# A change to a kernel

A Trainium2 kernel in Tile for eight cores. Each change is traced through the code before it is run; then its result is given, and at the end why.

## The inputs

From the reference program:

~~~python
D_MODEL = 2048
BATCH = 1
SEQ = 1024
DEPTH = 1
MIX_WIDTH = D_MODEL
LRU_WIDTH = MIX_WIDTH // 2
LRU_BLOCKS = 8
LRU_BLOCK_DIM = LRU_WIDTH // LRU_BLOCKS
CONV_WIDTH = 4
LRU_C = 8.0
ATT_WIDTH = MIX_WIDTH - LRU_WIDTH
ATT_HEADS = 8
HEAD_DIM = ATT_WIDTH // ATT_HEADS
KV_LATENT = 256
IDX_HEADS = 16
IDX_DIM = 64
INDEX_TOPK = 256
Q_BLOCK = 128
REL_BUCKETS = 32
REL_MAX_DIST = 128
EPS = 1e-6
IN_SIZES = (
    LRU_WIDTH,
    LRU_WIDTH,
    ATT_HEADS * HEAD_DIM,
    KV_LATENT,
    ATT_WIDTH,
    IDX_HEADS * IDX_DIM,
    IDX_DIM,
    IDX_HEADS,
)
IN_COLS = sum(IN_SIZES)
IN_SPLITS = tuple(int(v) for v in np.cumsum(IN_SIZES)[:-1])
kernel_name = "hymba_rglru_dsa_hybrid"
_drawn_inputs = setup_float32
def setup_float32(seed: int = 0) -> dict:
    key = jax.random.key(0)
    ks = jax.random.split(key, 20)
    f32 = jnp.float32
    nrm = lambda k, shape, scale: jax.random.normal(k, shape, f32) * scale
    a0 = jax.random.uniform(ks[9], (DEPTH, LRU_WIDTH), f32, 0.9, 0.999)
    s0 = a0 ** (1.0 / LRU_C)
    lam = jnp.log(s0) - jnp.log1p(-s0)
    return {
        "x": nrm(ks[0], (BATCH, SEQ, D_MODEL), 1.0),
        "norm_g": 1.0 + nrm(ks[1], (DEPTH, D_MODEL), 0.02),
        "w_in": nrm(ks[2], (DEPTH, D_MODEL, IN_COLS), D_MODEL ** -0.5),
        "conv_w": nrm(ks[3], (DEPTH, CONV_WIDTH, LRU_WIDTH), CONV_WIDTH ** -0.5),
        "conv_b": nrm(ks[4], (DEPTH, LRU_WIDTH), 0.01),
        "lru_wa": nrm(ks[5], (DEPTH, LRU_BLOCKS, LRU_BLOCK_DIM, LRU_BLOCK_DIM), LRU_BLOCK_DIM ** -0.5),
        "lru_ba": nrm(ks[6], (DEPTH, LRU_WIDTH), 0.01),
        "lru_wx": nrm(ks[7], (DEPTH, LRU_BLOCKS, LRU_BLOCK_DIM, LRU_BLOCK_DIM), LRU_BLOCK_DIM ** -0.5),
        "lru_bx": nrm(ks[8], (DEPTH, LRU_WIDTH), 0.01),
        "lru_lambda": lam,
        "ckv_norm_g": 1.0 + nrm(ks[10], (DEPTH, KV_LATENT), 0.02),
        "idx_k_norm_g": 1.0 + nrm(ks[11], (DEPTH, IDX_DIM), 0.02),
        "idx_k_norm_b": nrm(ks[12], (DEPTH, IDX_DIM), 0.01),
        "w_uk": nrm(ks[13], (DEPTH, ATT_HEADS, HEAD_DIM, KV_LATENT), HEAD_DIM ** -0.5),
        "w_uv": nrm(ks[14], (DEPTH, ATT_HEADS, KV_LATENT, HEAD_DIM), KV_LATENT ** -0.5),
        "w_out": nrm(ks[15], (DEPTH, MIX_WIDTH, D_MODEL), MIX_WIDTH ** -0.5),
        "rel_bias": nrm(ks[16], (REL_BUCKETS, ATT_HEADS), 0.5),
        "final_norm_g": 1.0 + nrm(ks[17], (D_MODEL,), 0.02),
    }
def setup_float32(seed=0):
    import zlib
    import numpy as np
    out = dict(_drawn_inputs(seed))
    spreads = {}
    factors = {'norm_g': 4.841,
     'conv_b': 10.77,
     'lru_ba': 64.0,
     'lru_bx': 64.0,
     'ckv_norm_g': 8.0,
     'idx_k_norm_g': 8.0,
     'idx_k_norm_b': 8.0,
     'final_norm_g': 8.002}
    for name, (base, spread) in spreads.items():
        noise = np.random.default_rng([zlib.crc32(name.encode()), seed]).standard_normal(out[name].shape)
        drawn = base * np.exp(spread * noise) if base else spread * noise
        out[name] = __import__('jax').numpy.asarray(drawn.astype(out[name].dtype))
    for name, factor in factors.items():
        out[name] = (out[name] * factor).astype(out[name].dtype)
    return out
def setup_inputs():
    return {k: jnp.asarray(v).astype(jnp.bfloat16) for k, v in setup_float32(0).items()}
~~~

## The kernel

This version passes the check below.

~~~python
import math
from contextlib import ExitStack
import ml_dtypes
import numpy as np
import concourse.bass as bass
from concourse.replica_groups import get_cc_xor_peer_info
from concourse import mybir
F32 = mybir.dt.float32
BF = mybir.dt.bfloat16
H16 = mybir.dt.float16
A = mybir.AluOpType
ACT = mybir.ActivationFunctionType
NEG = -1.0e30
EPS = 1e-6
S, D, K16 = 1024, 2048, 16
TOPK = 256
PLAN = ((1, 1), (2, 0), (2, 0), (2, 1), (1, 1), (2, 1))
NS2 = 4
NS4 = 6
SHARD = ("core_a", "core_b", "hbm")
def input_shard_spec():
    return {
        "conv_w": (None, None, SHARD),
        "conv_b": (None, SHARD),
        "lru_wa": (None, SHARD, None, None),
        "lru_ba": (None, SHARD),
        "lru_wx": (None, SHARD, None, None),
        "lru_bx": (None, SHARD),
        "lru_lambda": (None, SHARD),
    }
def _t5_bucket(dist):
    n = np.maximum(dist, 0)
    nf = np.maximum(n, 1).astype(np.float32)
    large = 16 + (np.log(nf / np.float32(16)) / np.float32(math.log(8.0)) * np.float32(16)).astype(np.int32)
    return np.where(n < 16, n, np.minimum(large, 31))
def _tables():
    bf = ml_dtypes.bfloat16
    i = np.arange(128)
    tbl = np.zeros((15, 128, 128), np.float32)
    for dlt in range(15):
        dd = dlt - 7
        tbl[dlt] = np.where(8 * (127 - i[None, :]) + dd <= 8 * i[:, None], 0.0, NEG)
    m = np.arange(256)
    oh = np.zeros((32, 15, 256), np.float32)
    for dlt in range(15):
        b = _t5_bucket(8 * (m - 127) - (dlt - 7))
        oh[b, dlt, m] = 1.0
    st = np.zeros((8, 128, 16), np.float32)
    for j in range(8):
        n = (8 * i + j + 1).astype(np.float64)
        st[j, :, 0] = 1.0 / n
        st[j, :, 1] = -np.sqrt(np.maximum(TOPK - 1, 0) / np.maximum(n - TOPK + 1, 1)) - 1e-3
        st[j, :, 2] = np.sqrt(np.maximum(n - TOPK, 0) / TOPK) + 1e-3
        st[j, :, 3] = np.where(n <= TOPK, -1.0e29, 0.0)
    st[:, :, 4:7] = (st[:, :, 2:3] - st[:, :, 1:2]) / 3
    st[:, :, 8:11] = np.arange(1, 4)
    st[:, :, 12:16] = 1024.5 - 2 * TOPK
    st[:, :, 12] = 1024.5 - TOPK
    return tbl.astype(bf), oh.reshape(32, 15 * 256).astype(bf), st
def kernel(tc, ins, outs, dbg=None):
    nc = tc.nc
    pid = nc.partition_id()
    G = [list(range(8))]
    x, w_in = ins["x"][0], ins["w_in"][0]
    out = outs[0][0]
    tbl_np, oh_np, st_np = _tables()
    tbl_d = nc.inline_tensor(tbl_np, name="c_tbl")
    oh_d = nc.inline_tensor(oh_np, name="c_oh")
    st_d = nc.inline_tensor(st_np, name="c_st")
    id_d = nc.inline_tensor(np.eye(128, dtype=np.float32), name="c_id")
    fl_d = nc.inline_tensor(np.ascontiguousarray(np.eye(128, dtype=np.float32)[::-1]), name="c_fl")
    v_d = nc.dram_tensor("v_bias", [8, 8, 256], BF)
    def dump(name, ap):
        if dbg is not None and name in dbg:
            nc.sync.dma_start(out=dbg[name][:, :], in_=ap)
    with ExitStack() as es:
        P = es.enter_context(tc.tile_pool(name="sb", bufs=1))
        PS = es.enter_context(tc.psum_pool(name="ps", bufs=1))
        def t(shape, dt, name, tag=None, bufs=1):
            return P.tile(shape, dt, name=name, tag=tag or name, bufs=bufs)
        def big(name):
            return PS.tile([128, 1024], F32, name=name, tag="big", bufs=2)
        def small(name, shape=(128, 512), dt=F32):
            return PS.tile(list(shape), dt, name=name, tag="small", bufs=4)
        V, AC, PO, TE = nc.vector, nc.scalar, nc.gpsimd, nc.tensor
        xT = t([128, K16, S], BF, "xT", tag="bigA")
        wv = w_in.rearrange("(k p) c -> p k c", p=128)
        x_own = t([128, D], BF, "x_own")
        idf = t([128, 128], F32, "idf")
        flf = t([128, 128], F32, "flf")
        flh = t([128, 128], H16, "flh")
        flb = t([128, 128], BF, "flb")
        g16 = t([16, 128], BF, "g16")
        rows8 = t([8, 128], BF, "rows8")
        cb = t([128, 8, 128], BF, "cb")
        st = t([128, 16], F32, "st")
        oh = t([32, 2048], BF, "oh", tag="acc")
        relb = t([32, 8], BF, "relb")
        gck = t([128, 256], BF, "gck")
        gik = t([128, 2, 64], BF, "gik")
        bik = t([128, 2, 64], BF, "bik")
        wax = t([128, 2, 128], BF, "wax")
        w_uk = t([128, 8, 256], BF, "w_uk")
        w_uv = t([128, 8, 2, 128], BF, "w_uv")
        k_src = t([128, 256], BF, "k_src")
        k_all = t([128, 8, 256], BF, "k_all")
        rr_src = t([128, 128], F32, "rr_src")
        rr_il = t([128, 8, 128], F32, "rr_all")
        qi_src = t([128, 8, 2, 128], BF, "qi_src", tag="qix", bufs=2)
        qi_all = t([128, 8, 2, 128], BF, "qi_all", tag="qix", bufs=2)
        c_src = t([128, 512], H16, "c_src")
        c_all = t([128, 8, 512], H16, "c_all")
        q_src = t([128, 8, 128], H16, "q_src", tag="s2", bufs=NS2)
        q_all = t([128, 8, 128], H16, "q_all")
        gb_src = t([128, 8, 128], H16, "gb_src", tag="s2", bufs=NS2)
        gb_all = t([128, 8, 128], H16, "gb_all")
        ya_src = t([128, 8, 128], H16, "ya_src", tag="s2", bufs=NS2)
        ya_all = t([128, 8, 128], H16, "ya_all")
        idh = t([128, 128], H16, "idh")
        idb = t([128, 128], BF, "idb")
        ones = t([128, 128], F32, "ones")
        nhalf = t([128, 2], F32, "nhalf")
        phalf = t([128, 1], F32, "phalf")
        gT = t([128, 16], F32, "gT")
        lru_s = t([128, 8], F32, "lru_s")
        hba = t([128, 2], F32, "hba")
        sp4 = t([128, 1], F32, "sp4")
        nsp4 = t([128, 1], F32, "nsp4")
        Wlo = t([128, K16, 208], BF, "Wlo", tag="Wlo")
        junk = t([128, D], BF, "junk", tag="o4")
        wA = [t([128, 4, 464], BF, f"wA{c}", tag="s4w", bufs=16) for c in range(4)]
        W16 = [t([128, 4, 464], H16, f"W16_{c}", tag="s4w", bufs=16) for c in range(4)]
        wB = [t([128, K16, 128], BF, f"wB{n}", tag="s4w", bufs=16) for n in range(4)]
        xg = xT[:].bitcast(H16)
        SY = nc.sync
        E = mybir.EngineType
        with tc.manual_schedule(engines={E.PE, E.DVE, E.Activation, E.Pool, E.SP}):
            PO.dma_start(out=g16[:], in_=ins["norm_g"][0].rearrange("(k p) -> k p", p=128))
            PO.dma_start(out=idf[:], in_=id_d[:, :])
            PO.dma_start(out=flf[:], in_=fl_d[:, :])
            PO.dma_start(out=rows8[0:4, :], in_=ins["conv_w"][0])
            PO.dma_start(out=rows8[4:5, :], in_=ins["conv_b"][:, :])
            PO.dma_start(out=rows8[5:6, :], in_=ins["lru_ba"][:, :])
            PO.dma_start(out=rows8[6:7, :], in_=ins["lru_bx"][:, :])
            PO.dma_start(out=rows8[7:8, :], in_=ins["lru_lambda"][:, :])
            def load_xT(k):
                SY.dma_start_transpose(out=xT[:, k, :], in_=x[:, k * 128:(k + 1) * 128])
            for c in range(4):
                ks = slice(4 * c, 4 * c + 4)
                SY.dma_start(out=wA[c][:, :, 0:128], in_=wv[:, ks, bass.ds(pid * 128 + 4352, 128)])
                load_xT(4 * c)
                SY.dma_start(out=wA[c][:, :, 128:208], in_=wv[:, ks, 5376:5456])
                SY.dma_start(out=wA[c][:, :, 208:464], in_=wv[:, ks, 3072:3328])
                for k in range(4 * c + 1, 4 * c + 4):
                    if k == 14:
                        SY.dma_start(out=x_own[:], in_=x.rearrange("(i j) d -> i j d", j=8)[:, bass.ds(pid, 1), :].rearrange("i j d -> i (j d)"))
                    load_xT(k)
            SY.dma_start(out=gck[:], in_=ins["ckv_norm_g"][0].partition_broadcast(128))
            for a in range(2):
                SY.dma_start(out=gik[:, a, :], in_=ins["idx_k_norm_g"][0].partition_broadcast(128))
                SY.dma_start(out=bik[:, a, :], in_=ins["idx_k_norm_b"][0].partition_broadcast(128))
            PO.dma_start(out=st[:], in_=st_d[bass.ds(pid, 1), :, :].rearrange("j q c -> q (j c)"))
            PO.dma_start(out=relb[:], in_=ins["rel_bias"][:, :])
            wcol = lambda n: wv[:, :, bass.ds(pid * 128 + (2048, 0, 1024, 3328)[n], 128)]
            for k in range(0, K16, 8):
                SY.dma_start(out=wB[1][:, k:k + 8, :], in_=wcol(1)[:, k:k + 8, :])
            SY.dma_start(out=cb[:], in_=tbl_d[bass.ds(7 - pid, 8), :, :].rearrange("r q i -> q r i"))
            SY.dma_start(out=oh[:], in_=oh_d[:, bass.ds((7 - pid) * 256, 2048)])
            SY.dma_start(out=wB[2][:], in_=wcol(2))
            V.memset(ones[:], 1.0)
            V.memset(nhalf[:], -0.5)
            V.memset(phalf[:], 0.5)
            V.tensor_copy(idb[:], idf[:])
            pg = small("pg", (128, 16), BF)
            TE.transpose(pg[:], g16[:], idb[0:16, 0:16])
            V.tensor_copy(gT[:], pg[:])
            V.tensor_copy(idh[:], idf[:])
            V.tensor_copy(flh[:], flf[:])
            V.tensor_copy(flb[:], flf[:])
            p_qi = big("p_qi")
            p_sh = small("p_sh")
            def scale_x(k):
                V.tensor_scalar(xg[:, k, :], xT[:, k, :], gT[:, k:k + 1], None, A.mult)
            for k in range(K16):
                w = wA[k // 4]
                wk, w16, wl = w[:, k % 4, :], W16[k // 4][:, k % 4, :], Wlo[:, k, :]
                V.tensor_scalar(w16, wk, gT[:, k:k + 1], None, A.mult)
                V.scalar_tensor_tensor(wl, wk[:, 0:208], gT[:, k:k + 1], w16[:, 0:208], A.mult, A.subtract)
                if k >= 3:
                    scale_x(k - 3)
                if k == 6:
                    pr8 = small("pr8", (128, 8), BF)
                    TE.transpose(pr8[:], rows8[:], idb[0:8, 0:8])
                    V.tensor_copy(lru_s[:], pr8[:])
                    V.tensor_scalar(hba[:], lru_s[:, 5:7], 0.5, None, A.mult)
                    AC.activation(sp4[:], lru_s[:, 7:8], ACT.Softplus, scale=-1.0)
                    V.tensor_scalar(sp4[:], sp4[:], 4.0, None, A.mult)
                    V.tensor_scalar(nsp4[:], sp4[:], -1.0, None, A.mult)
                own = xT[:, k, bass.ds(pid, 128, step=8)]
                TE.matmul(p_sh[:, 0:336], lhsT=own, rhs=w16[:, 128:464], start=(k == 0), stop=False)
                TE.matmul(p_sh[:, 0:80], lhsT=own, rhs=wl[:, 128:208], start=False, stop=(k == K16 - 1))
                for h in range(2):
                    ts = slice(512 * h, 512 * h + 512)
                    TE.matmul(p_qi[:, ts], lhsT=w16[:, 0:128], rhs=xT[:, k, ts], start=(k == 0), stop=False)
                for h in range(2):
                    ts = slice(512 * h, 512 * h + 512)
                    TE.matmul(p_qi[:, ts], lhsT=wl[:, 0:128], rhs=xT[:, k, ts], start=False, stop=(k == K16 - 1))
            recv = (k_all, qi_all, c_all, q_all, gb_all, ya_all, rr_il)
            for d in recv:
                PO.tensor_copy(d[:].rearrange("p r f -> p (r f)")[:, 0:16] if len(d.shape) == 3 else d[:, 0, 0, 0:16], xT[:, :, 0])
            cc_cm = tc.collective(replica_groups=G, shared_outs=[d[:] for d in recv], sems=7)
            cc = cc_cm.__enter__()
            def proj_part(n, ps, k0, k1):
                for k in range(k0, k1):
                    for h in range(2):
                        TE.matmul(ps[:, 512 * h:512 * h + 512], lhsT=wB[n][:, k, :], rhs=xg[:, k, 512 * h:512 * h + 512],
                                  start=(k == 0), stop=(k == K16 - 1))
            ssx = t([128, 2], F32, "ssx")
            emsx = t([128, 1], F32, "emsx")
            pw = t([128, 2], F32, "pw")
            dg = t([128, 128], F32, "dg")
            bst = t([128, 6], F32, "bst")
            bag = t([128, 2], F32, "bag")
            kr = t([128, 2], F32, "kr")
            kn = t([128, 2, 64], F32, "kn")
            knb = t([128, 2, 128], BF, "knb")
            cst = t([128, 2], F32, "cst")
            V.scalar_tensor_tensor(junk[:, 1024:2048], x_own[:, 1024:2048], 1.0, x_own[:, 1024:2048], A.mult, A.mult, accum_out=ssx[:, 1:2])
            AC.activation(junk[:, 0:1024], x_own[:, 0:1024], ACT.Square, accum_out=ssx[:, 0:1])
            qiv = [p_qi[:, 512 * h:512 * h + 512].rearrange("p (i s) -> p s i", s=8) for h in range(2)]
            AC.copy(qi_src[:, :, 0, 0:64], qiv[0])
            AC.copy(qi_src[:, :, 0, 64:128], qiv[1])
            V.tensor_scalar(ssx[:, 0:1], ssx[:, 0:1], ssx[:, 1:2], 1.0 / D, A.add, A.mult)
            V.tensor_scalar(emsx[:], ssx[:, 0:1], EPS, EPS, A.add, A.mult)
            V.bn_stats(bst[:], p_sh[:, 0:64])
            V.bn_aggr(bag[:], bst[:])
            V.tensor_scalar(kr[:, 0:1], bag[:, 1:2], emsx[:], None, A.add)
            PO.tensor_tensor(kr[:, 1:2], kr[:, 0:1], nhalf[:, 0:1], A.pow)
            V.tensor_scalar(pw[:, 0:1], ssx[:, 0:1], EPS, None, A.add)
            V.tensor_tensor(qi_src[:, :, 1, 0:64], qiv[0], qi_src[:, :, 0, 0:64], A.subtract)
            p_xa = big("p_xa")
            proj_part(1, p_xa, 0, 4)
            for a in range(2):
                V.tensor_scalar(kn[:, a, :], p_sh[:, 0:64], bag[:, 0:1], kr[:, 1:2], A.subtract, A.mult)
            AC.activation(junk[:, 0:256], p_sh[:, 80:336], ACT.Square, accum_out=cst[:, 0:1])
            V.tensor_tensor(kn[:], kn[:], gik[:], A.mult)
            V.tensor_tensor(kn[:], kn[:], bik[:], A.add)
            knf = kn[:].rearrange("p a b -> p (a b)")
            V.tensor_copy(knb[:, 0, :], knf)
            V.tensor_tensor(knb[:, 1, :], knf, knb[:, 0, :], A.subtract)
            p_kT = small("p_kT", (128, 256))
            for a in range(2):
                TE.matmul(p_kT[:, 128 * a:128 * a + 128], lhsT=knb[:, a, :], rhs=flb[:], start=True, stop=True)
            V.tensor_tensor(qi_src[:, :, 1, 64:128], qiv[1], qi_src[:, :, 0, 64:128], A.subtract)
            V.tensor_copy(k_src[:], p_kT[:])
            inc = cc.remote_dma_broadcast_einops(k_all[:], k_src[:], remote_sem=cc.sems[0], repeat="R p f -> S p R f")
            cc.wait_inc(cc.sems[0], inc, acquire=[k_all[:]])
            inc = cc.remote_dma_broadcast_einops(
                qi_all[:].rearrange("p r a b -> p r (a b)"), qi_src[:].rearrange("p r a b -> p r (a b)"),
                remote_sem=cc.sems[1], rearrange="R p S f -> S p R f")
            cc.wait_inc(cc.sems[1], inc, acquire=[qi_all[:]])
            V.tensor_scalar(pw[:, 1:2], cst[:, 0:1], 1.0 / 256, emsx[:], A.mult, A.add)
            PO.tensor_tensor(pw[:], pw[:], nhalf[:], A.pow)
            for k in range(13, 16):
                scale_x(k)
            V.tensor_scalar(dg[:], idf[:], pw[:, 0:1], None, A.mult)
            p_rr = small("p_rr", (128, 128))
            proj_part(1, p_xa, 4, 13)
            TE.matmul(p_rr[:], lhsT=ones[:], rhs=dg[:], start=True, stop=True)
            V.tensor_copy(rr_src[:], p_rr[:])
            inc = cc.remote_dma_broadcast_einops(rr_il[:], rr_src[:], remote_sem=cc.sems[6], repeat="R p f -> S p R f")
            cc.wait_inc(cc.sems[6], inc, acquire=[rr_il[:]])
            cn = junk[:, 1024:1280].bitcast(H16)
            V.scalar_tensor_tensor(cn, p_sh[:, 80:336], pw[:, 1:2], gck[:], A.mult, A.mult)
            vb = t([8, 2048], BF, "vb", tag="Wlo")
            for n in range(4):
                pv = small(f"pv{n}", (8, 512))
                TE.matmul(pv[:], lhsT=relb[:], rhs=oh[:, 512 * n:512 * n + 512], start=True, stop=True)
                AC.copy(vb[:, 512 * n:512 * n + 512], pv[:])
            proj_part(1, p_xa, 13, K16)
            wab = t([128, 16], F32, "wab")
            wsg = t([128, 16], F32, "wsg")
            AC.activation(wab[:], p_sh[:, 64:80], ACT.Abs)
            AC.activation(wsg[:], p_sh[:, 64:80], ACT.Sign)
            p_cT = small("p_cT", (128, 4, 128))
            TE.matmul(p_cT[:, 0:2, :], lhsT=flh[:], rhs=cn, start=True, stop=True)
            for ct in range(2):
                TE.matmul(p_cT[:, 2 + ct, :], lhsT=cn[:, ct * 128:ct * 128 + 128], rhs=flh[:], start=True, stop=True)
            V.tensor_copy(c_src[:], p_cT[:].rearrange("p a b -> p (a b)"))
            inc = cc.remote_dma_broadcast_einops(c_all[:], c_src[:], remote_sem=cc.sems[2], repeat="R p f -> S p R f")
            cc.wait_inc(cc.sems[2], inc, acquire=[c_all[:]])
            gates = [wB[0][:, 0, 0:1], wB[3][:, 0, 0:1], w_uk[:, 0, 0:1], wax[:, 0, 0:1], w_uv[:, 0, 0, 0:1]]
            for g in gates:
                PO.tensor_copy(g, qi_all[:, 7, 0, 0:1])
            SY.dma_start(out=w_uk[:], in_=ins["w_uk"][0].rearrange("h d c -> d h c"))
            SY.dma_start(out=wax[:, 0, :], in_=ins["lru_wa"][0, 0])
            SY.dma_start(out=wax[:, 1, :], in_=ins["lru_wx"][0, 0])
            SY.dma_start(out=wB[0][:], in_=wcol(0))
            SY.dma_start(out=wB[3][:], in_=wcol(3))
            SY.dma_start(out=w_uv[:], in_=ins["w_uv"][0].rearrange("h (t c) d -> c h t d", c=128))
            SY.dma_start(out=v_d[:, :, :].rearrange("h a m -> h (a m)"), in_=vb[:])
            LW = lambda name: t([128, 1024], F32, name, tag="s4w", bufs=16)
            ctmp, xc, av, om = LW("ctmp"), LW("xc"), LW("av"), LW("om")
            th = [LW("th0"), LW("th1")]
            bh = [t([128, 2, 8, 128], BF, f"bh{h}", tag="s4w", bufs=16) for h in range(4)]
            for h in range(8):
                bhd = SY.dma_start(out=bh[h // 2][:, h % 2, :, :], in_=bass.AP(v_d, h * 2048, [[1, 128], [256, 8], [1, 128]]))
            xa = t([128, 1027], F32, "xa", tag="xa")
            V.memset(xa[:, 0:3], 0.0)
            V.tensor_tensor(xa[:, 3:1027].rearrange("p (i r) -> p r i", r=8), p_xa[:].rearrange("p (i r) -> p r i", r=8), rr_il[:], A.mult)
        NR = 8
        acc = t([128, 1024], F32, "acc", tag="acc")
        xch = t([128, 1024], H16, "xch", tag="s2", bufs=NS2)
        LR = lambda name: t([128, 1024], F32, name, tag="s4", bufs=NS4)
        gfin = t([128, D], BF, "gfin", tag="Wlo")
        w_out, last = [], [bhd, bhd]
        def load_w_out(n):
            for k in range(len(w_out), len(w_out) + n):
                w = t([128, D], BF, f"wo{k}", tag="s4w", bufs=16)
                d = SY.dma_start(out=w[:], in_=ins["w_out"][0][128 * k:128 * k + 128, :])
                if len(last) >= 2:
                    tc.add_manual_dep(d.ins, last[-2].ins.name, mybir.DependencyInfo(mybir.DependencyClass.Sync, mybir.DependencyReason.DATA), reason="two loads in flight")
                last.append(d)
                w_out.append(w)
        L2 = lambda name: t([128, 1024], H16, name, tag="s2", bufs=NS2)
        flat = lambda a: a[:].rearrange("p a b -> p (a b)")
        p_ga = big("p_ga")
        ga, tha, gb, thb = L2("ga"), L2("tha"), L2("gb"), L2("thb")
        with tc.manual_schedule(engines={E.PE, E.DVE, E.Activation, E.Pool, E.SP}):
            def gate(n, h):
                pgt = small(f"p_gate{n}{h}")
                TE.matmul(pgt[:], lhsT=wax[:, n, :], rhs=xch[:, 512 * h:512 * h + 512], start=True, stop=True)
                AC.activation(th[n][:, 512 * h:512 * h + 512], pgt[:], ACT.Tanh, bias=hba[:, n:n + 1], scale=0.5)
            io8 = t([128, 8], F32, "io8")
            for n in range(8):
                PO.memset(io8[:, n:n + 1], float(n + 1))
            PO.tensor_scalar(ctmp[:], xa[:, 0:1024], lru_s[:, 0:1], lru_s[:, 4:5], A.mult, A.add)
            V.tensor_scalar(xc[:], xa[:, 1:1025], lru_s[:, 1:2], None, A.mult)
            for n in range(2, 4):
                V.scalar_tensor_tensor(xc[:], xa[:, n:n + 1024], lru_s[:, n:n + 1], xc[:], A.mult, A.add)
            PO.tensor_tensor(xc[:], xc[:], ctmp[:], A.add)
            def f_gates():
                for n in range(2):
                    gate(n, 0)
                    gate(n, 1)
                PO.tensor_scalar(th[1][:], th[1][:], 1.0, 1.0, A.add, A.mult)
                PO.tensor_tensor(th[1][:], th[1][:], xc[:], A.mult)
            def f_av():
                AC.activation(av[:], th[0][:], ACT.Exp, bias=nsp4[:], scale=nsp4[:])
                PO.tensor_tensor(om[:], av[:], av[:], A.mult)
            def f_decay():
                AC.activation(th[0][:], th[0][:], ACT.Tanh, bias=sp4[:], scale=sp4[:])
                PO.tensor_scalar(om[:], om[:], 1.0, 1.0, A.add, A.mult)
                PO.tensor_tensor(om[:], om[:], th[0][:], A.mult)
            fill = {
                2: lambda: V.tensor_copy(xch[:], xc[:]),
                3: f_gates,
                4: f_av,
                5: f_decay,
            }
            gsteps = [round(16 * n / 13) for n in range(14)]
            for s in range(8):
                R2 = [LR(f"R{2 * s + e}") for e in range(2)]
                for half in range(2):
                    rs = slice(4 * half, 4 * half + 4)
                    cs = slice(512 * half, 512 * half + 512)
                    pab = [small(f"sc{s}_{half}_{e}") for e in range(2)]
                    for n, (a, b) in enumerate(((0, 0), (1, 0), (0, 1))):
                        for e in range(2):
                            pr = slice(64 * e, 64 * e + 64)
                            TE.matmul(pab[e][:], lhsT=qi_all[pr, s, a, :], rhs=k_all[pr, rs, 128 * b:128 * b + 128],
                                      start=(n == 0), stop=(n == 2))
                    for e in range(2):
                        AC.activation(R2[e][:, cs], pab[e][:], ACT.Relu, scale=wab[:, 2 * s + e:2 * s + e + 1])
                    if 0 < 2 * s + half < 14:
                        proj_part(2, p_ga, gsteps[2 * s + half - 1], gsteps[2 * s + half])
                if s in fill:
                    fill[s]()
                for e in range(2):
                    hh = 2 * s + e
                    prev = flat(cb) if hh == 0 else acc[:]
                    V.scalar_tensor_tensor(acc[:], R2[e][:], wsg[:, hh:hh + 1], prev, A.mult, A.add)
                    if hh == 0:
                        cm = t([128, 1024], BF, "cm", tag="s2", bufs=NS2)
                        V.tensor_scalar(cm[:], flat(cb), -1.0, None, A.is_ge)
                    if hh == 12:
                        V.tensor_tensor(ga[:].rearrange("p (i r) -> p r i", r=8), p_ga[:].rearrange("p (i r) -> p r i", r=8), rr_il[:], A.mult)
            AC.activation(tha[:], ga[:], ACT.Tanh, scale=0.5)
            AC.activation(om[:], om[:], ACT.Sqrt)
            PO.tensor_scalar(tha[:], tha[:], 1.0, 0.25, A.add, A.mult)
            ksum = t([128, 2], F32, "ksum")
            M = LR("M")
            V.scalar_tensor_tensor(M[:], acc[:], 1.0, cm[:], A.mult, A.mult, accum_out=ksum[:, 0:1])
            V.scalar_tensor_tensor(M[:], M[:], 1.0, M[:], A.mult, A.mult, accum_out=ksum[:, 1:2])
            sc = t([128, 36], F32, "sc")
            mu, mm, sg, lo, hi, hib, wr, c1, nn = (sc[:, n:n + 1] for n in range(9))
            T4, c4, ind4, w0, w1, base = (sc[:, n:n + 3] for n in range(12, 36, 4))
            PO.tensor_scalar(mu, ksum[:, 0:1], st[:, 0:1], 1.0, A.mult, A.mult)
            PO.tensor_scalar(mm, mu, mu, 1 - 1e-4, A.mult, A.mult)
            PO.tensor_scalar(wr, mu, -1.0, mu, A.mult, A.max)
            PO.tensor_scalar(mu, wr, -2e-3, mu, A.mult, A.add)
            PO.tensor_scalar(wr, wr, 4e-3 / 3, 1.0, A.mult, A.mult)
            V.scalar_tensor_tensor(sg, ksum[:, 1:2], st[:, 0:1], mm, A.mult, A.subtract)
            PO.tensor_tensor(sg, sg, phalf[:], A.pow)
            V.scalar_tensor_tensor(lo, sg, st[:, 1:2], mu, A.mult, A.add)
            V.tensor_scalar(w0, st[:, 4:7], sg, wr, A.mult, A.add)
            V.tensor_scalar(T4[:, 0:2], st[:, 8:10], w0[:, 0:1], lo, A.mult, A.add)
            Sl = LR("Sl")
            PO.memset(om[:, 0:1], 1.0)
            PO.tensor_tensor(th[1][:], th[1][:], om[:], A.mult)
            PO.tensor_tensor(tha[:], tha[:], ga[:], A.mult)
            qabs = t([128, 8, 2, 128], H16, "qabs")
            PQ = {}
            def mm_qabs(n):
                pq = PQ[n] = small(f"pq{n}", (128, 4, 128))
                for e in range(2):
                    for ct in range(2):
                        TE.matmul(pq[:, 2 * e + ct, :], lhsT=w_uk[:, 2 * n + e, ct * 128:ct * 128 + 128], rhs=q_all[:, 2 * n + e, :], start=True, stop=True)
            def cp_qabs(n):
                AC.activation(qabs[:, 2 * n:2 * n + 2, :, :].rearrange("p h a b -> p (h a b)"), PQ[n][:].rearrange("p a b -> p (a b)"), ACT.Copy, scale=128 ** -0.5)
            def out_mm(half, src, c4):
                po = small(f"pout{half}{c4}")
                for k in range(8):
                    TE.matmul(po[:], lhsT=src[:, k, :], rhs=w_out[8 * half + k][:, 512 * c4:512 * c4 + 512], start=(k == 0), stop=(k == 7))
                return po
            def xres(c4):
                return xres2[c4 // 2][:, 512 * (c4 % 2):512 * (c4 % 2) + 512]
            def out_ya(c4):
                AC.copy(xres(c4), pouts[c4][:])
                add_x(c4)
            def add_x(c4):
                PO.tensor_tensor(xres(c4), xres(c4), x_own[:, 512 * c4:512 * c4 + 512], A.add)
            p_q = big("p_q")
            proj_part(0, p_q, 0, K16)
            p_gb = big("p_gb")
            proj_part(3, p_gb, 0, K16)
            def rec(n):
                if n == 2:
                    V.tensor_tensor_scan(th[1][:], av[:], th[1][:], 0.0, A.mult, A.add)
                elif n == 3:
                    V.tensor_tensor(ya_src[:].rearrange("p s i -> p i s"), tha[:].rearrange("p (i s) -> p i s", s=8),
                                    th[1][:].rearrange("p (i s) -> p i s", s=8), A.mult)
                    inc = cc.remote_dma_broadcast_einops(ya_all[:], ya_src[:], remote_sem=cc.sems[5], rearrange="R p S f -> S p R f")
                    cc.wait_inc(cc.sems[5], inc, acquire=[ya_all[:]])
                elif n == 1:
                    V.tensor_tensor(q_src[:], p_q[:].rearrange("p (i r) -> p r i", r=8), rr_il[:], A.mult)
                    inc = cc.remote_dma_broadcast_einops(q_all[:], q_src[:], remote_sem=cc.sems[3], rearrange="R p S f -> S p R f")
                    cc.wait_inc(cc.sems[3], inc, acquire=[q_all[:]])
                    V.tensor_scalar(Sl[:], acc[:], lo, None, A.subtract)
                elif n == 5:
                    V.tensor_tensor(gb[:].rearrange("p (r i) -> p r i", r=8), p_gb[:].rearrange("p (i r) -> p r i", r=8), rr_il[:], A.mult)
            load_w_out(K16)
            SY.dma_start(out=gfin[:], in_=ins["final_norm_g"][:].partition_broadcast(128))
            xres2 = [LR(f"xres{n}") for n in range(2)]
            PL = {}
            def e_bias(h):
                pl = PL[h] = big(f"pl{h}")
                for half in range(2):
                    TE.matmul(pl[:, 512 * half:512 * half + 512], lhsT=idb[:], rhs=bh[0][:, h, 4 * half:4 * half + 4, :], start=True, stop=False)
            def e_pl(h):
                pl = PL[h] if h < 2 else big(f"pl{h}")
                PL[h] = pl
                for half in range(2):
                    for ct in range(2):
                        TE.matmul(pl[:, 512 * half:512 * half + 512], lhsT=qabs[:, h, ct, :],
                                  rhs=c_all[:, 4 * half:4 * half + 4, 256 + 128 * ct:384 + 128 * ct], start=(ct == 0 and h > 1), stop=(ct == 1))
            for rd, (na, nv) in enumerate(PLAN):
                for n in range(na):
                    AC.activation(junk[:, 1024 * n:1024 * n + 1024], acc[:], ACT.Sign, bias=T4[:, n + 1:n + 2], scale=-1.0, accum_out=c4[:, n + 1:n + 2])
                if nv:
                    V.tensor_scalar(cm[:], acc[:], T4[:, 0:1], 0.0, A.is_lt, A.add, accum_out=c4[:, 0:1])
                if rd:
                    V.tensor_scalar(lo, nn, w1[:, 0:1], lo, A.mult, A.add)
                last_rd = rd == len(PLAN) - 1
                if last_rd:
                    V.tensor_tensor(hib, lo, w0[:, 0:1], A.add)
                else:
                    na1, nv1 = PLAN[rd + 1]
                    m = na1 + nv1
                    V.tensor_scalar(w1, w0, 1.0 / (1 + m), None, A.mult)
                    V.tensor_scalar(base[:, 0:m], st[:, 8:8 + m], w1[:, 0:1], lo, A.mult, A.add)
                rec(rd)
                V.scalar_tensor_tensor(ind4[:, 1 - nv:1 + na], c4[:, 1 - nv:1 + na], 0.0, st[:, 13 - nv:13 + na], A.add, A.is_le, accum_out=nn)
                if last_rd:
                    V.tensor_scalar(hi, nn, w0[:, 0:1], hib, A.mult, A.add)
                else:
                    V.scalar_tensor_tensor(T4[:, 1 - nv1:1 + na1], w0[:, 0:m], nn, base[:, 0:m], A.mult, A.add)
                    w0, w1 = w1, w0
                if rd == 3:
                    pouts = [out_mm(0, ya_all, c4) for c4 in range(2)]
                if rd == 2:
                    e_bias(0)
                    mm_qabs(0)
                    cp_qabs(0)
                    e_pl(0)
                if rd == 5:
                    out_ya(0)
                    e_bias(1)
                    e_pl(1)
                    mm_qabs(1)
                    pouts.append(out_mm(0, ya_all, 2))
            AC.activation(junk[:, 0:1024], acc[:], ACT.Sign, bias=hi, scale=-1.0, accum_out=c1)
            PO.tensor_scalar(c1, c1, 0.5, float(TOPK - 512), A.mult, A.add)
            PO.tensor_scalar(c1, c1, 1.0, 8.0, A.max, A.min)
            AC.activation(thb[:], gb[:], ACT.Tanh, scale=0.5)
            PO.tensor_scalar(thb[:], thb[:], 1.0, 1.0, A.add, A.mult)
            PO.tensor_tensor(flat(gb_src), thb[:], gb[:], A.mult)
            AC.copy(xres(1), pouts[1][:])
            cp_qabs(1)
            mm_qabs(2)
            inc = cc.remote_dma_broadcast_einops(gb_all[:], gb_src[:], remote_sem=cc.sems[4], rearrange="R p S f -> S p R f")
            cc.wait_inc(cc.sems[4], inc, acquire=[gb_all[:]])
            V.scalar_tensor_tensor(M[:], acc[:], hi, Sl[:], A.is_lt, A.mult)
            m8 = t([128, 8], F32, "m8")
            V.max(m8[:], M[:])
            V.tensor_scalar(m8[:], m8[:], 0.0, st[:, 3:4], A.max, A.add)
            oneh = t([128, 8], F32, "oneh")
            th_ = t([128, 1], F32, "theta")
            V.scalar_tensor_tensor(oneh[:], io8[:], c1, m8[:], A.is_equal, A.mult, accum_out=th_[:])
            mb = t([128, 1024], BF, "mb")
            V.tensor_scalar(mb[:], Sl[:], th_[:], NEG, A.is_lt, A.mult)
            dump("acc", acc[:]); dump("mb", mb[:])
            LMs = t([128, 2, 1024], F32, "LMs", tag="bigA")
            yb = t([128, 8, 128], H16, "yb", tag="q_all")
            PR, Z, DZ, PP, PT, OT, MX, PY = {}, {}, {}, {}, {}, {}, {}, {}
            def bm(h):
                return bh[h // 2][:, h % 2, :, :].rearrange("p r i -> p (r i)")
            def e_bm(h, eng):
                eng.tensor_tensor(bm(h), bm(h), mb[:], A.add)
            def e_ttr(h):
                MX[h] = t([128, 1], F32, f"mx{h}", tag="mx", bufs=4)
                V.tensor_tensor_reduce(LMs[:, h % 2, :], PL[h][:], bm(h) if h > 1 else mb[:], -1.0, 3.0e38, A.add, A.min, MX[h][:])
            def e_exp(h):
                PR[h] = t([128, 8, 128], H16, f"pr{h}", tag="s2", bufs=NS2)
                Z[h] = t([128, 1], F32, f"z{h}", tag="z", bufs=4)
                AC.activation(flat(PR[h]), LMs[:, h % 2, :], ACT.Exp, bias=MX[h][:], scale=-1.0, accum_out=Z[h][:])
            def e_norm(h):
                DZ[h] = t([128, 128], H16, f"dz{h}", tag="dz", bufs=2)
                V.reciprocal(Z[h][:], Z[h][:])
                V.tensor_scalar(DZ[h][:], idh[:], Z[h][:], None, A.mult)
            def e_pp(h):
                PT[h] = t([128, 8, 128], H16, f"pT{h}", tag="qix", bufs=2)
                for half in range(2):
                    pp = small(f"pp{h}{half}")
                    for r in range(4):
                        TE.matmul(pp[:, 128 * r:128 * r + 128], lhsT=PR[h][:, 4 * half + r, :], rhs=DZ[h][:], start=True, stop=True)
                    PP[h, half] = pp
            def e_pT(h, copy, half):
                copy(PT[h][:, 4 * half:4 * half + 4, :].rearrange("p a b -> p (a b)"), PP[h, half][:])
            def e_po(h):
                po = small(f"po{h}", (128, 2, 128))
                for ct in range(2):
                    for r in range(8):
                        TE.matmul(po[:, ct, :], lhsT=c_all[:, r, ct * 128:ct * 128 + 128], rhs=PT[h][:, r, :], start=(r == 0), stop=(r == 7))
                OT[h] = t([128, 2, 128], H16, f"oT{h}", tag="oT", bufs=2)
                AC.copy(OT[h][:], po[:])
            def e_py(h):
                if h < 7:
                    PY[0] = small(f"py{h}", (128, 2, 128))
                py = PY[0][:, h // 7, :]
                for ct in range(2):
                    TE.matmul(py, lhsT=w_uv[:, h, ct, :], rhs=OT[h][:, ct, :], start=(ct == 0), stop=(ct == 1))
                V.scalar_tensor_tensor(yb[:, h, :], py, 0.5, gb_all[:, h, :], A.mult, A.mult)
            e_ttr(0)
            e_exp(0)
            AC.copy(xres(2), pouts[2][:])
            cp_qabs(2)
            e_pl(2)
            mm_qabs(3)
            e_ttr(1)
            e_bm(2, V)
            for h in range(3, 8):
                e_bm(h, PO)
            for c4 in range(1, 3):
                add_x(c4)
            e_norm(0)
            for i in range(8):
                if 0 < i < 6:
                    e_pl(i + 2)
                e_pp(i)
                if i + 1 < 8:
                    e_exp(i + 1)
                if i + 2 < 8:
                    e_ttr(i + 2)
                e_pT(i, AC.copy, 0)
                e_pT(i, V.tensor_copy, 1)
                if i + 1 < 8:
                    e_norm(i + 1)
                if i == 0:
                    cp_qabs(3)
                if i > 0:
                    e_po(i - 1)
                if i == 7:
                    p_out = {n: big(f"p_out{n}") for n in (2, 3)}
                    for k in range(8):
                        TE.matmul(p_out[3][:, 0:512], lhsT=ya_all[:, k, :], rhs=w_out[k][:, 1536:2048], start=(k == 0), stop=False)
                if i > 1:
                    e_py(i - 2)
            p_out.update({n: small(f"p_out{n}") for n in range(2)})
            def out_yb(c4, k):
                TE.matmul(p_out[c4][:, 0:512], lhsT=yb[:, k, :],
                          rhs=w_out[8 + k][:, 512 * c4:512 * c4 + 512], start=(k == 0 and c4 < 3), stop=(k == 7))
            for c4 in range(4):
                out_yb(c4, 0)
            e_po(7)
            e_py(6)
            for k in range(1, 6):
                for c4 in range(4):
                    out_yb(c4, k)
                if k == 3:
                    e_py(7)
            dump("ya", flat(ya_all)); dump("yb", flat(yb))
            fs = t([128, 4], F32, "fs")
            fr = t([128, 1], F32, "fr")
            o_src = t([128, 4, 512], BF, "o_src", tag="acc")
            def times_g(c4, eng):
                xr = xres2[c4 // 2][:, 512 * (c4 % 2):512 * (c4 % 2) + 512]
                eng.tensor_tensor(xr, xr, gfin[:, 512 * c4:512 * c4 + 512], A.mult)
            for c4 in range(4):
                for k in range(6, 8):
                    out_yb(c4, k)
                V.tensor_tensor(xres(c4), p_out[c4][:, 0:512], xres(c4) if c4 < 3 else x_own[:, 1536:2048], A.add)
                AC.activation(junk[:, 512 * c4:512 * c4 + 512], xres2[c4 // 2][:, 512 * (c4 % 2):512 * (c4 % 2) + 512], ACT.Square, accum_out=fs[:, c4:c4 + 1])
                if c4 < 2:
                    times_g(c4, PO)
            times_g(2, V)
            V.tensor_reduce(fr[:], fs[:], mybir.AxisListType.X, A.add)
            V.tensor_scalar(fr[:], fr[:], 1.0 / D, EPS, A.mult, A.add)
            times_g(3, V)
            PO.tensor_tensor(fr[:], fr[:], nhalf[:, 0:1], A.pow)
            cc_cm.__exit__(None, None, None)
            o_big = t([128, 4, 8, 512], BF, "o_big", tag="bigA")
            ov = out.rearrange("(i r) c -> i r c", r=8)
            with tc.collective(replica_groups=G, shared_outs=[o_big[:]], sems=4) as oc:
                for c4 in range(4):
                    if c4 % 2:
                        AC.activation(o_src[:, c4, :], xres(c4), ACT.Copy, scale=fr[:])
                    else:
                        V.tensor_scalar(o_src[:, c4, :], xres(c4), fr[:], None, A.mult)
                for arm in tc.SwitchCoreId([E.Pool, E.SP, E.Activation], n=128):
                    rank = arm.logical % 8
                    if rank:
                        peer = get_cc_xor_peer_info(arm.logical, rank, node_id_4=arm.node_id_4)
                        for c4 in range(4):
                            oc.remote_dma(o_big[:, c4, rank, :], o_src[:, c4, :], remote_sem=oc.sems[c4], pid=peer.peer_pid,
                                          routing_id=peer.peer_routing_id, dma_engine_mask=peer.peer_dma_mask)
                        continue
                    oc.wait_entry_barrier(synchronizes=[])
                    n = sum(bin(get_cc_xor_peer_info(arm.logical ^ r, r, node_id_4=arm.node_id_4).peer_dma_mask).count("1") for r in range(1, 8))
                    for c4 in range(4):
                        oc.wait_inc(oc.sems[c4], n, acquire=[o_big[:, c4]])
                    for c4 in range(4):
                        cs = slice(512 * c4, 512 * c4 + 512)
                        AC.dma_start(out=ov[:, 0, cs], in_=o_src[:, c4, :])
                        SY.dma_start(out=ov[:, 1:8, cs], in_=o_big[:, c4, 1:8, :])
~~~

## The check

Each version is built for the chip and then run in the instruction-level simulator with its race detector on. The run must end, and the outputs must be finite and agree with the reference within bounds. A version can fail by a data race, a semaphore race, a deadlock, NaN or inf, wrong values, a read of memory that it has not written, or a refusal by the build. The simulator fills memory that was never written with NaN and refuses most reads of bytes that still belong to an earlier tile. Tile gives a tile its slot at its first write; tiles of one tag take their slots in the order in which the code first writes them, while other ready work may be reordered; a deadlock over slots is found when the kernel is built.

## Change 1, to the kernel above

~~~diff
--- before.py
+++ after.py
@@ -563,10 +563,7 @@
                 V.scalar_tensor_tensor(yb[:, h, :], py, 0.5, gb_all[:, h, :], A.mult, A.mult)
             e_ttr(0)
             e_exp(0)
-            AC.copy(xres(2), pouts[2][:])
-            cp_qabs(2)
             e_pl(2)
-            mm_qabs(3)
             e_ttr(1)
             e_bm(2, V)
             for h in range(3, 8):
@@ -580,13 +577,19 @@
                 e_pp(i)
                 if i + 1 < 8:
                     e_exp(i + 1)
-                if i + 2 < 8:
+                if i == 0:
+                    cp_qabs(2)
+                    AC.copy(xres(2), pouts[2][:])
+                if i + 2 < 8 and i != 5:
                     e_ttr(i + 2)
                 e_pT(i, AC.copy, 0)
                 e_pT(i, V.tensor_copy, 1)
                 if i + 1 < 8:
                     e_norm(i + 1)
-                if i == 0:
+                if i == 5:
+                    e_ttr(i + 2)
+                if i == 1:
+                    mm_qabs(3)
                     cp_qabs(3)
                 if i > 0:
                     e_po(i - 1)
~~~

### Trace

1. The diff, hunk by hunk.
 - Before the head loop, `AC.copy(xres(2), pouts[2][:])`, `cp_qabs(2)` and `mm_qabs(3)` are deleted. They touch xres2[1] (tag s4), qabs heads 4 to 7, and PSUM tag small.
 - In the loop at i == 0, `cp_qabs(2)` and the xres(2) copy return after `e_exp(i + 1)`.
 - `e_ttr(7)` moves from its place at i == 5 to after `e_norm(6)`, still in trip 5. It touches LMs half 1, PL[7] and MX.
 - `mm_qabs(3)` and `cp_qabs(3)` run at i == 1, before `e_po(0)`.

2. Is qabs written before each `e_pl`? `cp_qabs(n)` fills heads 2n and 2n+1. `e_pl(2)`, before the loop, needs head 2, which `cp_qabs(1)` wrote after the search rounds. `e_pl(3)` at i=1 uses the same pair. `e_pl(4)` at i=2 needs `cp_qabs(2)`, issued at i=0; `e_pl(6)` at i=4 needs `cp_qabs(3)`, issued at i=1. Every head has its writer first.

3. Does tag small (4 slots) still turn over? The first-write order is pq0, pout0, pout1, pq1, pout2, pq2, pp00, pp01, pp10, pp11, pq3, po0.
 - pp00 and pp01 reuse the slots of pout1 and pq1, whose readers `AC.copy(xres(1), ...)` and `cp_qabs(1)` are already issued.
 - If the slots pass on in that order, pp10 and pp11 reuse pout2 and pq2, whose readers now run on ScalarE at i=0, ahead of `e_pT(0, AC.copy, 0)`. Those readers wait only on matmuls issued before the loop.
 - In that order pq3 and po0 take pp00 and pp01, released by the two `e_pT(0, ...)` copies.
 No ScalarE reader waits on a later TensorE write that waits on it, so no cycle forms here.

4. Does the later `e_ttr(7)` stall anything? In trip 5 VectorE runs the second `e_pT(5)`, `e_norm(6)`, then `e_ttr(7)`. `e_norm(6)` needs `e_exp(6)`, already issued on ScalarE and fed by `e_ttr(6)` from trip 4. LMs half 1 was read by `e_exp(5)` in trip 4. `e_exp(7)` comes in trip 6, after its data. The big slot of PL[7] is wanted again only at i=7 by p_out. This closes.

5. Who else touches xres(2)? Between the two hunks, unchanged, stands `for c4 in range(1, 3): add_x(c4)`, and `add_x` is `PO.tensor_tensor(xres(c4), xres(c4), x_own[...], A.add)`. It is an in-place read and write. For c4=1 the operand is xres2[0][:, 512:1024], filled earlier by `AC.copy(xres(1), pouts[1][:])`. For c4=2 it is `xres2[1][:, 0:512]`.

6. Has anything written xres2[1] before `add_x(2)`? `out_ya(0)` writes xres2[0][:, 0:512], and the copy for c4=1 writes the other half of xres2[0]. The only earlier writer of xres2[1] was the deleted `AC.copy(xres(2), ...)`; it now appears inside trip i=0, after `add_x(2)` in program order. The block is a manual schedule, and `add_x(2)` carries no dependency on a copy traced later. The first instruction naming xres2[1] is therefore the GpSimd add, which reads 512 columns that no write has filled under that name.

7. What lies in those bytes? Tag s4 has NS4=6 slots. First writes run R0 to R15, M, Sl, xres0, xres1, so xres1 is number 19 counted from 0; by rotation its slot is 19 mod 6 = 1, last held by R13 (13 mod 6 = 1). The bytes are an earlier tile's Relu scores. The check refuses such a read.

8. If that read were let through, would the result be right? The later ScalarE copy would overwrite xres(2) with `pouts[2]` alone. The final `V.tensor_tensor(xres(c4), p_out[c4]..., xres(c4) ...)` for c4=2 would then lack the x residual in columns 1024 to 1535, and the squared sum would be wrong as well. That is a second consequence, met only later.

9. Weighing: the PSUM, qabs and LMs moves close. The add in step 6 precedes its only source on every schedule, because the copy is later in the code and the add waits for nothing from it. The forecast is a refused read of bytes of xres2[1] that still belong to an earlier tile, with wrong values as the lesser alternative.

Verdict before the run: it reads memory that it has not written, or goes out of bounds (chance of passing: 2 in 100).

### Result

The version read memory that it had not written, or went out of bounds.

~~~text
concourse.bass_interp.WorkerFailure: Worker process crashed during simulation: 1 (exit code 1), 2 (exit code 1), 3 (exit code 1), 4 (exit code 1), 5 (exit code 1), 6 (exit code 1), 7 (exit code 1), 8 (exit code 1)
Worker 1 raised RuntimeError: Attempt to read data for sbuf tensor xres1_919 (id: 133) accessed memory that's potentially conflicting with
- R13_744 (line 80, id: 108)
(The other workers' errors are in this exception's `raised`, and on stderr.)
~~~

## Trying a fix

Steps 6 and 7 already found this fault. The message's `xres1_919` is the tile `xres2[1]`, and `R13_744` is the earlier s4 tile whose bytes `add_x(2)` reads. The add has to follow the moved `AC.copy(xres(2), pouts[2][:])`, so it joins that copy in trip 0.

~~~diff
--- before.py
+++ after.py
@@ -569,6 +569,5 @@
             for h in range(3, 8):
                 e_bm(h, PO)
-            for c4 in range(1, 3):
-                add_x(c4)
+            add_x(1)
             e_norm(0)
             for i in range(8):
@@ -581,4 +580,5 @@
                     cp_qabs(2)
                     AC.copy(xres(2), pouts[2][:])
+                    add_x(2)
                 if i + 2 < 8 and i != 5:
                     e_ttr(i + 2)
~~~

The copy becomes the first write of `xres2[1]`, and the GpSimd add then waits for it and adds the residual once, ahead of the final sum. The added wait leads back only to work issued earlier, and GpSimd has issued `e_bm(3)` to `e_bm(7)` by then, so no cycle is seen. A second fault could hide in the moved small tiles, but pp10, pp11, pq3 and po0 each find their old readers already issued. Chance of passing: 94 in 100.

The patched version passed the check.

The run confirms that the split adds end the refused read and that the moved lines pass together; it shows nothing of any one of them alone, and the patched version was not run on a chip. The patch cures the fault and undoes no line of the change. It gives up the freedom of `add_x(2)` to run before the copy's new place in trip 0. `add_x(2)` could also stand after the loop, ahead of the final sum.

## Why change 1 failed

The deciding rule is the check's own: most reads of bytes that still belong to an earlier tile are refused, this one among them, and Tile gives a tile its slot at its first write. Tile also makes a read wait for writes earlier in the code, not later ones. Before the change, the copy above the loop was both that first write and the add's source.

A chip would be harmed too, by the code: the later copy would overwrite the add's result, so the residual would be lost and the `Square` sum behind `fr`, which scales the whole row, would be wrong (not run).

The trace in hindsight. Steps 6 and 7 decided it, and the message bears both out. Step 3's list of small-tag writes agrees with the code, pq3 and po0 following pp10 and pp11. Some details are off, and none changes a closure. Step 1 says that the three deleted lines touch qabs heads 4 to 7; of them only `cp_qabs(2)` writes qabs, and it writes heads 4 and 5, while heads 6 and 7 are written by `cp_qabs(3)`, which stood in the loop already. Step 3's "wait only on matmuls" misses that, in the failing version, the moved copy into `xres(2)` also waits for the earlier `add_x(2)`, whose bytes it overwrites. In step 4, `p_out[3]`, written at i == 7, follows `PL[6]` in the two big slots, so the slot of `PL[7]` goes to `p_out[2]`, first written by `out_yb` after the loop. The result settles the refused read. Step 8's missing residual was not run; in the patched version the add follows the copy, so it does not arise. The closures of steps 2 to 4 are supported by the patched version, which keeps those moves and passes the check. No step rested on left-out lines.

To carry over. When a copy that first fills a tile is moved later, look for an in-place update of that tile left at the old place, even in lines the diff does not alter, and check that the fill still precedes it.
